# A change to a kernel

A Trainium2 kernel in raw Bass. Each change is traced through the code before it is run; then its result is given, and at the end why.

## The inputs

From the reference program:

~~~python
D_MODEL = 2048
BATCH = 1
SEQ = 256
DEPTH = 1
MLA_HEADS = 16
MLA_QK_DIM = 128
MLA_V_DIM = 128
MLA_Q_RANK = 512
MLA_KV_RANK = 256
IDX_HEADS = 16
IDX_DIM = 64
IDX_TOPK_MAX = 256
Q_BLOCK = 128
GLA_HEADS = 4
GLA_KEY_DIM = D_MODEL // 2
GLA_VAL_DIM = D_MODEL
GLA_GATE_RANK = 16
GLA_GATE_TAU = 16.0
GLA_CHUNK = 64
FFN_HIDDEN = -(-8 * D_MODEL // (3 * 256)) * 256
N_MIXERS = 2
DEEPNORM_ALPHA = (2 * DEPTH) ** 0.25
DEEPNORM_BETA = (8 * DEPTH) ** -0.25
NORM_EPS = 1e-5
kernel_name = "hybrid_dsa_gla_deepnorm"
_drawn_inputs = setup_inputs
def setup_inputs(seed: int = 0) -> dict:
    key = jax.random.key(seed)
    ks = iter(jax.random.split(key, 64))
    def nrm(shape, scale):
        return jax.random.normal(next(ks), shape, jnp.float32) * scale
    def gain(n):
        return 1.0 + nrm((n,), 0.02)
    D, F = D_MODEL, FFN_HIDDEN
    beta = DEEPNORM_BETA
    inp = {"x": nrm((BATCH, SEQ, D), 1.0)}
    inp["l0_w_in"] = nrm((D, MLA_Q_RANK + MLA_KV_RANK + IDX_DIM + IDX_HEADS), D ** -0.5)
    inp["l0_q_norm"] = gain(MLA_Q_RANK)
    inp["l0_kv_norm"] = gain(MLA_KV_RANK)
    inp["l0_w_uq"] = nrm((MLA_Q_RANK, MLA_HEADS * MLA_QK_DIM), MLA_Q_RANK ** -0.5)
    inp["l0_w_qidx"] = nrm((MLA_Q_RANK, IDX_HEADS * IDX_DIM), MLA_Q_RANK ** -0.5)
    inp["l0_w_uk"] = nrm((MLA_HEADS, MLA_QK_DIM, MLA_KV_RANK), MLA_KV_RANK ** -0.5)
    inp["l0_w_uv"] = nrm((MLA_HEADS, MLA_KV_RANK, MLA_V_DIM), MLA_KV_RANK ** -0.5)
    inp["l0_w_out"] = nrm((MLA_HEADS * MLA_V_DIM, D), beta * (MLA_HEADS * MLA_V_DIM) ** -0.5)
    inp["l0_ln1_g"] = gain(D)
    inp["l0_ln1_b"] = nrm((D,), 0.02)
    inp["l0_ffn_gate"] = nrm((D, F), D ** -0.5)
    inp["l0_ffn_up"] = nrm((D, F), D ** -0.5)
    inp["l0_ffn_down"] = nrm((F, D), beta * F ** -0.5)
    inp["l0_ln2_g"] = gain(D)
    inp["l0_ln2_b"] = nrm((D,), 0.02)
    inp["l1_w_in"] = nrm((D, 2 * GLA_KEY_DIM + 2 * GLA_VAL_DIM + GLA_GATE_RANK), D ** -0.5)
    inp["l1_w_gk_up"] = nrm((GLA_GATE_RANK, GLA_KEY_DIM), GLA_GATE_RANK ** -0.5)
    inp["l1_b_gk"] = nrm((GLA_KEY_DIM,), 0.1)
    inp["l1_head_norm"] = gain(GLA_VAL_DIM // GLA_HEADS)
    inp["l1_w_out"] = nrm((GLA_VAL_DIM, D), beta * GLA_VAL_DIM ** -0.5)
    inp["l1_ln1_g"] = gain(D)
    inp["l1_ln1_b"] = nrm((D,), 0.02)
    inp["l1_ffn_gate"] = nrm((D, F), D ** -0.5)
    inp["l1_ffn_up"] = nrm((D, F), D ** -0.5)
    inp["l1_ffn_down"] = nrm((F, D), beta * F ** -0.5)
    inp["l1_ln2_g"] = gain(D)
    inp["l1_ln2_b"] = nrm((D,), 0.02)
    return inp
def setup_inputs(seed=0):
    import zlib
    import numpy as np
    out = dict(_drawn_inputs(seed))
    spreads = {}
    factors = {'l0_q_norm': 5.219,
     'l0_kv_norm': 8.0,
     'l0_ln1_g': 2.674,
     'l0_ln1_b': 2.734,
     'l0_ln2_g': 2.791,
     'l0_ln2_b': 2.75}
    for name, (base, spread) in spreads.items():
        noise = np.random.default_rng([zlib.crc32(name.encode()), seed]).standard_normal(out[name].shape)
        drawn = base * np.exp(spread * noise) if base else spread * noise
        out[name] = __import__('jax').numpy.asarray(drawn.astype(out[name].dtype))
    for name, factor in factors.items():
        out[name] = (out[name] * factor).astype(out[name].dtype)
    return out
~~~

## The kernel

This version passes the check below. Parts that the changes do not touch are left out, as marked.

~~~python
from contextlib import ExitStack
import numpy as np
import concourse.bass as bass
from concourse import mybir
F32 = mybir.dt.float32
F32R = mybir.dt.float32r
ACT = mybir.ActivationFunctionType
ALU = mybir.AluOpType
AX = mybir.AxisListType
P = 128
D = 2048
S = 256
TOK = S // P
KD = D // P
Q_RANK = 512
KV_RANK = 256
IDX_DIM = 64
IDX_HEADS = 16
HEADS = 16
HD = 128
# ... lines 21 to 28 left out
KQ = Q_RANK // P
KV = KV_RANK // P
GH = 4
GROUPS = HEADS // GH
KEYS = S + P
MASKED = 1e30
NOT_CAUSAL = -3.0e38
TAKEN = -3.4e38
NOT_TAKEN = -3.2e38
RAW_ELEMS = 2048
HALF = RAW_ELEMS // 2
RING = 4
IN_COLS = S + W_IN
IN_SLOTS = 7
IN_RING = 3
IN_HELD = 6
IN_CUT = S + Q_RANK
TWO_PARTS = 4
IN_SPLITS = KD + TWO_PARTS
WARM = 5
TURN_AT = 2
R_QIDX = IN_SPLITS // 2
R_GROUP = 12
R_OUT = R_GROUP + 2 * GROUPS
# ... lines 53 to 59 stand in the diff
COL_GROUPS = D // GC
OUT_K = HALF // GC
OUT_HALVES = KD // OUT_K
DOWN_K = (2, 1) * 4 + (2, 2) * 8
# ... lines 64 to 74 stand in the diff
def in_parts(k):
    if k < TWO_PARTS:
        return (2 * k, 0, IN_CUT), (2 * k + 1, IN_CUT, IN_COLS)
    return ((k + TWO_PARTS, 0, IN_COLS),)
def fills(r):
    return (r - R_QIDX) // RING + 1
def layer_kernel(nc, a):
    ctx = ExitStack()
    with ctx:
        def sb(name, shape, dt=F32):
            return ctx.enter_context(nc.sbuf_tensor(name, shape, dt))
        def sem(name):
            return ctx.enter_context(nc.semaphore(name))
        raw = sb("raw", [P, RING, RAW_ELEMS])
        w_hi = sb("w_hi", [P, RING, HALF], F32R)
        w_lo = sb("w_lo", [P, RING, HALF], F32R)
        base_a = nc.sbuf_base
        act_t = sb("act_t", [P, KD, 2, S], F32R)
        base_r = nc.sbuf_base
# ... lines 94 to 96 left out
        low = sb("low", [P, 2, S])
# ... lines 98 to 102 left out
        def at(base):
            offset = [base]
            def place(name, shape, dt=F32):
                t = nc.alloc_sbuf_tensor_at(name, shape, dt, offset=offset[0])
                offset[0] += int(np.prod(shape[1:])) * 4
                return t
            return place
# ... lines 110 to 116 stand in the diff
        top8 = place("top8", [P, TOK, 8])
        place = at(base_a)
        in_hi = place("in_hi", [P, IN_RING, IN_COLS], F32R)
        in_lo = place("in_lo", [P, IN_RING, IN_COLS], F32R)
        place = at(base_r)
        held_hi = place("held_hi", [P, IN_HELD, IN_COLS], F32R)
        held_lo = place("held_lo", [P, IN_HELD, IN_COLS], F32R)
        place = at(base_a)
        out_hi = place("out_hi", [P, RING, HALF], F32R)
        out_lo = place("out_lo", [P, RING, HALF], F32R)
        place = at(base_r + HEADS * 2 * S * 4)
        gu_hi = place("gu_hi", [P, RING, HALF], F32R)
        gu_lo = place("gu_lo", [P, RING, HALF], F32R)
        place = at(base_r)
        down_hi = place("down_hi", [P, RING, HALF], F32R)
        down_lo = place("down_lo", [P, RING, HALF], F32R)
        place = at(base_r)
        o_t = place("o_t", [P, HEADS, 2, S], F32R)
        relu = place("relu", [P, RELU, KEYS])
# ... lines 136 to 141 stand in the diff
        cq_t = place("cq_t", [P, KQ, 2, S], F32R)
        ckv_t = place("ckv_t", [P, KV, 2, S], F32R)
# ... lines 144 to 149 stand in the diff
        ssq = small[:, 0:4]
        rms_v = small[:, 4:8]
        rstd4 = small[:, 8:12]
# ... lines 153 to 161 left out
        acc = ctx.enter_context(nc.psum_tensor("acc", [P, 4, 512], F32))
        tp = ctx.enter_context(nc.psum_tensor("tp", [P, 4, 512], F32))
# ... lines 164 to 174 left out
        lo_done = sem("lo_done")
# ... lines 176 to 184 left out
        proj_t = sem("proj_t")
        c_hi = sem("c_hi")
        c_lo = sem("c_lo")
        in_q_full = sem("in_q_full")
# ... lines 189 to 200 stand in the diff
        qk_full = sem("qk_full")
        neg_done = sem("neg_done")
        min_done = sem("min_done")
# ... lines 204 to 238 left out
        def used_out(g, h):
            n = OUT_HALVES - 1
            return (pe_used, KD - 1 + n * g + h + 1) if h < n else (acc_full, M_OUT + g + 1)
        def used_ffn(tile, j):
            return (pe_used, USED_FFN + 3 * (tile - 1) + j + 1) if j < 3 else (ffn_full, tile + 1)
# ... lines 244 to 255 stand in the diff
            def load(r, slot, dst_elems, src):
                sp.wait_ge(lo_done, AFTER_IN.get(r, 2 * r - 6) if isinstance(r, int) else 2 * r - 6)
                sp.dma_start(raw[:, slot, 0:dst_elems], src).then_inc(raw_full[slot], 16)
            sp.dma_start(raw_in[:, 0, 0:IN_CUT], a["x_w"][0][:, 0:IN_CUT]).then_inc(in_first, 16)
            sp.dma_start(raw_in[:, 0, IN_CUT:IN_COLS], a["x_w"][0][:, IN_CUT:IN_COLS]).then_inc(in_full[0], 16)
            for k in range(1, KD):
                if k >= IN_SLOTS:
                    sp.wait_ge(lo_done, in_parts(k - IN_SLOTS)[-1][0] + 1)
                sp.dma_start(raw_in[:, k % IN_SLOTS, :], a["x_w"][k]).then_inc(in_full[k % IN_SLOTS], 16)
            def rows(dst, first, full):
                for n in range(2):
                    row = a["ln_rows"][first + n:first + n + 1, :].broadcast_to([P, D])
                    sp.dma_start(dst[:, n, :], row).then_inc(full, 16)
# ... lines 269 to 280 left out
            sp.wait_ge(pv_full, HEADS)
# ... lines 282 to 307 left out
        def _(act):
# ... lines 309 to 312 left out
            def hi_in(k):
                slot = k % IN_SLOTS
                for v, c0, c1 in in_parts(k):
# ... lines 316 to 319 left out
                    if k < KD - IN_HELD:
                        if k >= IN_RING:
                            act.wait_ge(pe_used, k - IN_RING + 1)
                        dst = in_hi[:, k % IN_RING, c0:c1]
                    else:
                        dst = held_hi[:, k - KD + IN_HELD, c0:c1]
                    act.activation(dst, raw_in[:, slot, c0:c1], ACT.Copy).then_inc(hi_done, 1)
            def hi_static(v):
# ... lines 328 to 342 stand in the diff
                hi_static(2 * R_QIDX + half)
            def square(n, src, width):
                if n > 0:
                    act.wait_ge(ssq_done, n)
                act.activation(sq[:, 0:width], src, ACT.Square,
# ... lines 348 to 350 left out
            def take_kv(t):
                act.wait_ge(in_kv_full, t + 1)
                act.activation(proj[:, t, c_kv:c_idx + IDX_DIM], acc[:, 2 * t + 1, 0:KV_RANK + IDX_DIM],
                               ACT.Copy).then_inc(proj_done, 1)
                act.activation(proj[:, t, c_idx + IDX_DIM:c_end], acc[:, 2 * t + 1, KV_RANK:W_IN - Q_RANK],
                               ACT.Copy).then_inc(proj_done, 1)
# ... lines 357 to 368 left out
            def c_hi_step(n):
                act.wait_ge(proj_t, n + 1)
                dst = cq_t[:, n, 0, :] if n < KQ else ckv_t[:, n - KQ, 0, :]
                act.activation(dst, tp[:, n % 4, (n // 4) * S:(n // 4 + 1) * S], ACT.Copy,
                               scale=rms_g[:, n:n + 1]).then_inc(c_hi, 1)
            for n in range(KQ):
                c_hi_step(n)
            hi_static(2 * R_QIDX + 2)
            take_kv(1)
# ... lines 378 to 418 stand in the diff
                    act.activation(o_t[:, s - 4, 0, :], tp[:, 3, 0:S], ACT.Copy).then_inc(o_hi, 1)
                if 3 <= s < HEADS + 3:
                    act.wait_ge(pt_full, s - 2)
                    act.activation(prob_t[:, (s - 3) % 2, :], tp[:, 2, 0:KEYS], ACT.Copy).then_inc(pt_done, 1)
                if s < HEADS:
                    for t in range(TOK):
                        act.wait_ge(min_done, 2 * s + t + 1)
                        cols = slice(0, P) if t == 0 else slice(P, KEYS)
# ... lines 427 to 437 stand in the diff
                    act.wait_ge(raw_full[slot], 16 * raw_count)
                act.wait_ge(*used)
                act.activation(w_hi[:, (2 * slot + half) % RING, 0:n], raw[:, slot, first:first + n],
                               ACT.Copy).then_inc(hi_done, 1)
# ... lines 442 to 449 stand in the diff
            def hi_static_to(dst, used, r, half):
                if half == 0:
                    act.wait_ge(raw_full[r % RING], 16 * fills(r))
                if used is not None:
                    act.wait_ge(*used)
                act.activation(dst, raw[:, r % RING, half * HALF:(half + 1) * HALF], ACT.Copy).then_inc(hi_done, 1)
# ... lines 456 to 466 left out
            def turned_hi(t, c):
                act.wait_ge(xt_full, CHUNKS * t + c + 1)
                src = tp[:, c, :].rearrange("p (k s) -> p k s", s=P)
                act.activation(act_t[:, 4 * c:4 * c + 4, 0, t * P:(t + 1) * P], src, ACT.Copy).then_inc(xt_hi, 1)
# ... lines 471 to 528 left out
            for h in range(HELD + RING, len(DOWN_K)):
# ... lines 530 to 532 left out
                act.activation(down_hi[:, h - HELD - RING, 0:DOWN_K[h] * GC],
                               raw[:, h // 2 % RING, h % 2 * HALF:h % 2 * HALF + DOWN_K[h] * GC],
                               ACT.Copy).then_inc(hi_done, 1)
# ... lines 536 to 539 left out
        def _(dve):
            dve.memset(low[:], 0.0).then_inc(warm_set, 1)
            def lo_in(k):
                for v, c0, c1 in in_parts(k):
                    dve.wait_ge(hi_done, v + 1)
                    if k < KD - IN_HELD:
                        hi_, lo_ = in_hi[:, k % IN_RING, c0:c1], in_lo[:, k % IN_RING, c0:c1]
                    else:
                        n = k - KD + IN_HELD
                        hi_, lo_ = held_hi[:, n, c0:c1], held_lo[:, n, c0:c1]
                    dve.tensor_tensor(lo_, raw_in[:, k % IN_SLOTS, c0:c1], hi_, ALU.subtract).then_inc(lo_done, 1)
            def lo_static(v):
                r, half = divmod(v, 2)
# ... lines 553 to 561 stand in the diff
                lo_static(2 * R_QIDX + half)
            def rms_chain(n, width):
                cols = slice(TOK * n, TOK * n + TOK)
                mean, root, inv = rstd4[:, cols], rms_v[:, cols], rms_r[:, cols]
                dve.wait_ge(ssq_done, TOK * n + TOK)
                dve.tensor_scalar(mean, ssq[:, cols], 1.0 / width, EPS, ALU.mult, ALU.add).then_inc(rms_var, 1)
# ... lines 568 to 570 left out
                dve.tensor_tensor(root, inv, inv, ALU.mult).then_inc(rms_inv, 1)
                dve.wait_ge(rms_inv, 4 * n + 2)
                dve.scalar_tensor_tensor(out=root, in0=root, scalar=-0.5, in1=mean, op0=ALU.mult,
                                         op1=ALU.mult).then_inc(rms_inv, 1)
                dve.wait_ge(rms_inv, 4 * n + 3)
                dve.scalar_tensor_tensor(out=mean, in0=root, scalar=1.5, in1=inv, op0=ALU.add,
                                         op1=ALU.mult).then_inc(rms_inv, 1)
                dve.wait_ge(rms_inv, 4 * n + 4)
            def c_lo_step(n):
                dve.wait_ge(c_hi, n + 1)
                hi_, lo_ = (cq_t[:, n, 0, :], cq_t[:, n, 1, :]) if n < KQ else \
                    (ckv_t[:, n - KQ, 0, :], ckv_t[:, n - KQ, 1, :])
                dve.scalar_tensor_tensor(out=lo_, in0=tp[:, n % 4, (n // 4) * S:(n // 4 + 1) * S],
                                         scalar=rms_g[:, n:n + 1], in1=hi_, op0=ALU.mult,
                                         op1=ALU.subtract).then_inc(c_lo, 1)
            rms_chain(0, Q_RANK)
            dve.tensor_scalar(proj[:, 1, 0:Q_RANK], acc[:, 2, :], rstd4[:, 1:2], None,
                              ALU.mult).then_inc(proj_q1_done, 1)
            for n in range(KQ):
                c_lo_step(n)
# ... lines 591 to 603 stand in the diff
                dve.wait_ge(relu_done, h + 1)
# ... lines 605 to 632 stand in the diff
                    dve.wait_ge(top_step, 4 * n)
                for t, cols in blocks:
                    dve.max(top8[:, t, :], src[:, cols]).then_inc(top_step, 1)
# ... lines 636 to 646 stand in the diff
                    dve.tensor_tensor(o_t[:, s - 4, 1, :], tp[:, 3, 0:S], o_t[:, s - 4, 0, :],
                                      ALU.subtract).then_inc(o_lo, 1)
                if s < HEADS:
                    dve.wait_ge(qk_full, s + 1)
                    dve.scalar_tensor_tensor(out=neg_s[:, s % 2, :], in0=tp[:, s % 2, 0:KEYS],
                                             scalar=-ATTN_SCALE, in1=key_bias[:], op0=ALU.mult,
                                             op1=ALU.add).then_inc(neg_done, 1)
# ... lines 654 to 659 left out
                    for t, cols in blocks:
                        dve.tensor_reduce(row_min[:, s % 2, t:t + 1], neg_s[:, s % 2, cols], AX.X, ALU.min)\
                           .then_inc(min_done, 1)
                if s == HEADS:
# ... lines 664 to 683 stand in the diff
                h = (2 * slot + half) % RING
                dve.tensor_tensor(w_lo[:, h, 0:n], raw[:, slot, first:first + n], w_hi[:, h, 0:n],
                                  ALU.subtract).then_inc(lo_done, 1)
            def residual(g, t, m0, n0):
                part = xn[:, t, g * GC:(g + 1) * GC]
                if t == 0:
                    dve.wait_ge(acc_t0_full, m0 - M_OUT + g + 1)
                else:
                    dve.wait_ge(acc_full, m0 + g + 1)
                dve.scalar_tensor_tensor(out=part, in0=part, scalar=ALPHA, in1=acc[:, 2 * (g % 2) + t, :],
                                         op0=ALU.mult, op1=ALU.add).then_inc(res_done, 1)
                dve.wait_ge(res_done, n0 + TOK * g + t + 1)
                dve.bn_stats(stats[:, t, 6 * g:6 * g + 6], part).then_inc(stat_done, 1)
            def lo_to(dst, src_hi, v, slot, half, n=HALF):
                dve.wait_ge(hi_done, v + 1)
                dve.tensor_tensor(dst, raw[:, slot, half * HALF:half * HALF + n], src_hi,
# ... lines 700 to 706 stand in the diff
                    else:
                        lo_loop(v, h % 2, h // 2)
                    if g == COL_GROUPS - 1 and h in (4, 6):
                        residual(g - 1, h // 2 - 2, M_OUT, 0)
                    elif 0 < g < COL_GROUPS - 1 and h in (2, 4):
                        residual(g - 1, h // 2 - 1, M_OUT, 0)
            for j in range(4):
                lo_to(gu_lo[:, j, :], gu_hi[:, j, :], 2 * R_FFN + j, j // 2, j % 2)
            def row_stats(t, n):
# ... lines 716 to 718 left out
                dve.tensor_scalar(ln_v[:, t:t + 1], mean_var[:, 2 * t + 1:2 * t + 2], EPS, None, ALU.add)                   .then_inc(var_done, 1)
# ... lines 720 to 722 left out
            def centre(t, c, rows_, scaled):
                part = xn[:, t, c * 512:(c + 1) * 512]
                dve.scalar_tensor_tensor(out=part, in0=part, scalar=mean_var[:, 2 * t:2 * t + 1],
                                         in1=rows_[:, 0, c * 512:(c + 1) * 512], op0=ALU.subtract,
                                         op1=ALU.mult).then_inc(scaled, 1)
            def shift(t, c, rows_, scaled, done):
                part = xn[:, t, c * 512:(c + 1) * 512]
                dve.wait_ge(scaled, CHUNKS * t + c + 1)
                dve.scalar_tensor_tensor(out=part, in0=part, scalar=ln_r[:, t:t + 1],
                                         in1=rows_[:, 1, c * 512:(c + 1) * 512], op0=ALU.mult,
                                         op1=ALU.add).then_inc(done, 1)
# ... lines 734 to 739 left out
            def turned_lo(t, c):
                dve.wait_ge(xt_hi, CHUNKS * t + c + 1)
                dve.tensor_tensor(act_t[:, 4 * c:4 * c + 4, 1, t * P:(t + 1) * P],
                                  tp[:, c, :].rearrange("p (k s) -> p k s", s=P),
                                  act_t[:, 4 * c:4 * c + 4, 0, t * P:(t + 1) * P], ALU.subtract)                   .then_inc(xt_lo, 1)
# ... lines 745 to 817 left out
        def _(pool):
            pool.memset(table_in[:], 1.0).then_inc(table_set, 1)
            pool.memset(ident[:], 0.0).then_inc(ident_done, 1)
            pool.wait_ge(ident_done, 1)
            pool.affine_select(out=ident[:], in_=ident[:], compare_op=ALU.not_equal, fill=1.0, base=0,
                               pattern=[[-1, P]], channel_multiplier=1).then_inc(ident_done, 1)
# ... lines 824 to 848 stand in the diff
                    pool.tensor_scalar(prob[:, s % 3, cols], prob[:, s % 3, cols],
# ... lines 850 to 864 stand in the diff
            def in_product(k, t, b):
                c0, c1 = ((S, IN_CUT), (IN_CUT, IN_COLS))[b]
                tok = slice(t * P, (t + 1) * P)
                if k < KD - IN_HELD:
                    hi_, lo_ = in_hi[:, k % IN_RING, :], in_lo[:, k % IN_RING, :]
                else:
                    hi_, lo_ = held_hi[:, k - KD + IN_HELD, :], held_lo[:, k - KD + IN_HELD, :]
# ... lines 872 to 875 left out
            def in_wait(k, part):
                parts = in_parts(k)
                if part < len(parts):
                    pe.wait_ge(lo_done, parts[part][0] + 1)
# ... lines 880 to 897 left out
            def turn(t, tiles):
                for n in tiles:
                    last = pe.transpose(tp[:, n % 4, (n // 4) * S + t * P:(n // 4) * S + (t + 1) * P],
                                        proj[:, t, n * P:(n + 1) * P], ident[:])
                    if t == TOK - 1:
                        last.then_inc(proj_t, 1)
# ... lines 904 to 906 left out
            for k in range(first_held, KD):
                if k == first_held + TURN_AT:
                    pe.wait_ge(ident_done, 2)
                    pe.wait_ge(proj_q0_done, 1)
                    pe.wait_ge(proj_q1_done, 1)
                    for t in range(TOK):
# ... lines 913 to 942 stand in the diff
                for t, c0, n in ((0, 0, P), (1, P, S)):
# ... lines 944 to 970 stand in the diff
                for x, part in ((0, parts[0]), (0, parts[1]), (1, parts[0])):
                    last = pe.matmul(acc[:, bank0 + t, :], lhs[:, k, x, t * P:(t + 1) * P],
                                     part[:, w, n * GC:(n + 1) * GC],
                                     start=(start and x == 0 and part is parts[0]), stop=(stop and x == 1))
                return last
            def wide(bank0, lhs, w, k_n, stop):
                def of(t, k, n):
                    return product(bank0, t, lhs, k, (w_hi, w_lo), w, n, k == 0, stop and (k, n) == k_n[-1])
                if stop:
# ... lines 980 to 984 left out
                    last.then_inc(acc_full, 1)
                    return None
                for k, n in k_n:
                    for t in range(TOK):
                        last = of(t, k, n)
                return last
# ... lines 991 to 997 stand in the diff
                    pe.wait_ge(lo_done, 2 * R_OUT + OUT_HALVES * g + h + 1)
                if g == 0:
                    pe.wait_ge(o_lo, ks[-1] + 1)
                end = ks[-1] == KD - 1
# ... lines 1002 to 1020 stand in the diff
                    u = s - 2
                    pe.wait_ge(prob_done, 2 * u + 2)
                    if u >= 1:
                        pe.wait_ge(pt_done, u)
                    for n in range(KEYS // P):
                        last = pe.transpose(tp[:, 2, n * P:(n + 1) * P], prob[:, u % 3, n * P:(n + 1) * P],
                                            ident[:])
                    last.then_inc(pt_full, 1)
                if s >= 3:
                    u = s - 3
                    g, h = divmod(u, GH)
# ... lines 1032 to 1045 stand in the diff
                if t == 1:
                    pe.wait_ge(xt_lo, c + 1)
                for n in range(4):
                    k = 4 * c + n
                    last = pe.transpose(tp[:, c, n * P:(n + 1) * P], xn[:, t, k * P:(k + 1) * P], ident[:])
                last.then_inc(xt_full, 1)
            def last_out_group():
                g = COL_GROUPS - 1
                pe.wait_ge(res_done, TOK * (g - 1))
                for t in range(TOK):
                    for h in range(OUT_HALVES):
                        if t == 0:
                            pe.wait_ge(lo_done, 2 * R_OUT + OUT_HALVES * g + h + 1)
# ... lines 1059 to 1064 left out
                        elif h == OUT_HALVES - 1:
                            last.then_inc(*((acc_t0_full, 1) if t == 0 else (acc_full, 1)))
# ... lines 1067 to 1069 left out
            def first_tile():
                def one(t, up, k):
                    j, e0 = 2 * up + k // 8, (k % 8) * P
                    cols = slice(t * P, (t + 1) * P)
# ... lines 1074 to 1078 left out
                pe.wait_ge(lo_done, 2 * R_FFN + 4)
# ... lines 1080 to 1185 left out
~~~

## The check

Each version is built for the chip and then run in the instruction-level simulator with its race detector on. The run must end, and the outputs must be finite and agree with the reference within bounds. A version can fail by a data race, a semaphore race, a deadlock, NaN or inf, wrong values, a read of memory that it has not written, or a refusal by the build. The simulator fills memory that was never written with NaN and refuses most reads of bytes that still belong to an earlier tile.

## Change 1, to the kernel above

~~~diff
--- before.py
+++ after.py
@@ -53,7 +53,10 @@
 R_FFN = R_OUT + KD
 R_DOWN = R_FFN + 2 * KF
 POOL_NORM = HEADS - GH
-PIECE_AT = (0, 2, 4, 5)
+EARLY = 6
+TILE_AFTER = (6, 10)
+PIECE_OF = {s: s + EARLY for s in range(4 * GROUPS - EARLY)}
+MORE = range(2 * R_GROUP + 4, 2 * R_GROUP + 8)
 RELU = 3
 CHUNKS = D // 512
 GC = 512
@@ -64,11 +67,14 @@
 DOWN_BLOCKS = len(DOWN_K) // 2
 DOWN_K0 = tuple(sum(DOWN_K[:h]) for h in range(len(DOWN_K)))
 HELD = len(DOWN_K) - 2 * RING
-M_QIDX = 0
-M_GROUP = M_QIDX + IDX_HEADS * IDX_DIM // P
-M_PER_GROUP = 2 * GH + TOK
+M_PIECE = (1, 1, 2, 2)
+M_PER_GROUP = sum(M_PIECE)
+M_GROUP = 4
 M_OUT = M_GROUP + GROUPS * M_PER_GROUP
 M_DOWN = M_OUT + COL_GROUPS
+def first_bank(s):
+    g, j = divmod(s, 4)
+    return M_GROUP + M_PER_GROUP * g + sum(M_PIECE[:j])
 USED_FFN = KD - 1 + (OUT_HALVES - 1) * COL_GROUPS
 USED_DOWN = USED_FFN + 3 * (KF - 1)
 AFTER_IN = {R_QIDX: IN_SPLITS - 3, R_QIDX + 1: IN_SPLITS - 2, R_QIDX + 2: IN_SPLITS, R_QIDX + 3: IN_SPLITS}
@@ -110,7 +116,7 @@
         place = at(base_a)
         q_t = place("q_t", [P, 2, GH, S])
         k_t = place("k_t", [P, 2, GH, S])
-        v_n = place("v_n", [P, 2, TOK, GH * HD])
+        v_a = place("v_a", [P, 2, TOK, GH * HD])
         score = place("score", [P, KEYS])
         work = place("work", [P, KEYS])
         key_bias = place("key_bias", [P, KEYS])
@@ -136,6 +142,10 @@
         neg_s = place("neg_s", [P, 2, KEYS])
         prob = place("prob", [P, 3, KEYS])
         prob_t = place("prob_t", [P, 2, KEYS])
+        v_b = place("v_b", [P, TOK, GH * HD])
+        place = at(base_r)
+        more_hi = place("more_hi", [P, 4, HALF], F32R)
+        more_lo = place("more_lo", [P, 4, HALF], F32R)
         place = at(base_r + 2 * IN_HELD * IN_COLS * 4)
         PROJ = Q_RANK + KV_RANK + 2 * IDX_DIM + IDX_HEADS
         proj = place("proj", [P, TOK, PROJ])
@@ -144,6 +154,8 @@
         kidx_t = place("kidx_t", [P, S])
         qidx_t = place("qidx_t", [P, IDX_HEADS * IDX_DIM // P, S])
         sq = place("sq", [P, Q_RANK])
+        not_causal = place("not_causal", [P, KEYS])
+        masked = place("masked", [P, P])
         rms_g = place("rms_g", [P, KQ + KV])
         ln1_rows = at(base_r + (KF * 2 * S - 2 * D) * 4)("ln1_rows", [P, 2, D])
         ln2_rows = at(base_a)("ln2_rows", [P, 2, D])
@@ -189,12 +201,12 @@
         in_kv_full = sem("in_kv_full")
         acc_full = sem("acc_full")
         acc_t0_full = sem("acc_t0_full")
-        low_done = sem("low_done")
-        comb_done = sem("comb_done")
+        taken = sem("taken")
         logits_full = sem("logits_full")
         relu_done = sem("relu_done")
         score_step = sem("score_step")
-        score_masked = sem("score_masked")
+        mask_set = sem("mask_set")
+        mask_done = sem("mask_done")
         top_step = sem("top_step")
         bias_raw = sem("bias_raw")
         bias_done = sem("bias_done")
@@ -244,12 +256,18 @@
         def used_down(g, h):
             n = len(DOWN_K) - 1
             return (pe_used, USED_DOWN + n * g + h + 1) if h < n else (acc_full, M_DOWN + g + 1)
+        def split_place(v):
+            return (more_hi, more_lo) if v in MORE else (w_hi, w_lo)
+        def before_split(v):
+            if v < 2 * R_QIDX + RING or v in MORE:
+                return None
+            return used_static(v - RING if v - RING not in MORE else v - 2 * RING)
+        values = (v_a[:, 0, :, :], v_a[:, 1, :, :], v_b)
         def used_static(v):
             if v < 2 * R_GROUP:
-                return acc_full, 2 * (v - 2 * R_QIDX) + 2
+                return acc_full, v - 2 * R_QIDX + 1
             if v < 2 * R_OUT:
-                g, j = divmod(v - 2 * R_GROUP, 4)
-                return acc_full, M_GROUP + g * M_PER_GROUP + (2, 4, 8, 10)[j]
+                return acc_full, first_bank(v - 2 * R_GROUP + 1)
             return used_out(*divmod(v - 2 * R_OUT, OUT_HALVES))
         @block.sync
         def _(sp):
@@ -328,15 +346,29 @@
                 r, half = divmod(v, 2)
                 if half == 0:
                     act.wait_ge(raw_full[r % RING], 16 * fills(r))
-                if v >= 2 * R_QIDX + RING:
-                    act.wait_ge(*used_static(v - RING))
-                act.activation(w_hi[:, v % RING, :], raw[:, r % RING, half * HALF:(half + 1) * HALF],
+                if before_split(v) is not None:
+                    act.wait_ge(*before_split(v))
+                act.activation(split_place(v)[0][:, v % RING, :], raw[:, r % RING, half * HALF:(half + 1) * HALF],
                                ACT.Copy).then_inc(hi_done, 1)
-            def take_low(m):
+            def take(m, dst):
                 act.wait_ge(acc_full, m + 1)
-                if m >= 2:
-                    act.wait_ge(comb_done, m - 1)
-                act.activation(low[:, m % 2, :], acc[:, m % 4, S:2 * S], ACT.Copy).then_inc(low_done, 1)
+                src = acc[:, m % 4, :]
+                if len(dst.shape) == 3:
+                    src = src.rearrange("p (n s) -> p n s", s=S)
+                act.activation(dst, src, ACT.Copy).then_inc(taken, 1)
+            def take_qidx(m):
+                take(m, qidx_t[:, 2 * m:2 * m + 2, :])
+            def take_piece(s):
+                g, j = divmod(s, 4)
+                m = first_bank(s)
+                if j < 2:
+                    take(m, q_t[:, g % 2, 2 * j:2 * j + 2, :])
+                elif j == 2:
+                    for n in range(2):
+                        take(m + n, k_t[:, g % 2, 2 * n:2 * n + 2, :])
+                else:
+                    for t in range(TOK):
+                        take(m + t, values[g % 3][:, t, :])
             for k in range(KD):
                 hi_in(k)
             for half in range(2):
@@ -378,41 +410,37 @@
             act.wait_ge(rms_var, 2)
             act.activation(rms_v[:, TOK:2 * TOK], rstd4[:, TOK:2 * TOK], ACT.Sqrt).then_inc(rms_sqrt, 1)
             hi_static(2 * R_QIDX + 3)
-            take_low(0)
+            take_qidx(0)
             act.wait_ge(rms_inv, 8)
             for t in range(TOK):
                 act.activation(proj[:, t, c_kv:c_idx], proj[:, t, c_kv:c_idx], ACT.Copy,
                                scale=rstd4[:, TOK + t:TOK + t + 1]).then_inc(proj_done, 1)
-            for m in range(1, M_GROUP):
-                take_low(m)
-                if m % 2 == 1:
-                    hi_static(2 * R_GROUP + m // 2)
-                if m == 4:
-                    for n in range(KQ, KQ + KV):
-                        c_hi_step(n)
-                    act.wait_ge(proj_t, KQ + KV + 1)
-                    act.activation(kidx_t[:], tp[:, 2, S:2 * S], ACT.Copy).then_inc(c_hi, 1)
+            hi_static(2 * R_GROUP)
+            take_qidx(1)
+            hi_static(2 * R_GROUP + 1)
+            for n in range(KQ, KQ + KV):
+                c_hi_step(n)
+            act.wait_ge(proj_t, KQ + KV + 1)
+            act.activation(kidx_t[:], tp[:, 2, S:2 * S], ACT.Copy).then_inc(c_hi, 1)
+            take_qidx(2)
+            hi_static(2 * R_GROUP + 2)
+            take_qidx(3)
             for h in range(IDX_HEADS):
                 act.wait_ge(logits_full, h + 1)
                 if h >= RELU:
                     act.wait_ge(score_step, 2 * (h - RELU + 1))
                 act.activation(relu[:, h % RELU, :], tp[:, h % 4, 0:KEYS], ACT.Relu,
                                scale=IDX_SCALE).then_inc(relu_done, 1)
-            def piece(s):
-                g, j = divmod(s, 4)
-                m0 = M_GROUP + g * M_PER_GROUP
-                if j < 3:
-                    for m in {0: (0, 1), 1: (2, 3), 2: (4, 5, 6, 7)}[j]:
-                        take_low(m0 + m)
-                else:
-                    for t in range(TOK):
-                        m = m0 + 8 + t
-                        act.wait_ge(acc_full, m + 1)
-                        act.activation(v_n[:, g % 2, t, 0:S], acc[:, m % 4, 0:S], ACT.Copy)\
-                           .then_inc(low_done, 1)
-            for s in range(4):
-                piece(s)
-                hi_static(2 * R_GROUP + 4 + s)
+                if h == TILE_AFTER[1] + 2:
+                    take_piece(0)
+                if h == 3:
+                    hi_static(2 * R_GROUP + 3)
+                if h in (6, 9, 12, 15):
+                    hi_static(MORE[h // 3 - 2])
+            for s in range(1, EARLY):
+                take_piece(s)
+            hi_static(2 * R_GROUP + 8)
+            hi_static(2 * R_GROUP + 9)
             for s in range(HEADS + 4):
                 if s >= 4:
                     act.wait_ge(pv_full, s - 3)
@@ -427,11 +455,12 @@
                         act.activation(prob[:, s % 3, cols], neg_s[:, s % 2, cols], ACT.Exp, scale=-1.0,
                                        bias=row_min[:, s % 2, t:t + 1],
                                        accum_out=row_sum[:, s % 2, t:t + 1]).then_inc(exp_done, 1)
-                if s + 4 < HEADS:
-                    piece(s + 4)
-                    hi_static(2 * R_GROUP + 8 + s)
+                if s in PIECE_OF:
+                    take_piece(PIECE_OF[s])
+                if s < 12:
+                    hi_static(2 * R_GROUP + 10 + s)
                 if s in (HEADS, HEADS + 1):
-                    hi_static(2 * R_OUT + 4 + s - HEADS)
+                    hi_static(2 * R_OUT + 6 + s - HEADS)
             def hi_loop(used, raw_count, half, slot, n=HALF, first=None):
                 first = half * n if first is None else first
                 if half == 0:
@@ -442,8 +471,6 @@
             def out_half(h, g):
                 hi_loop(used_out(g, h - 4) if h >= 4 else used_out(g - 1, h + 4), fills(R_OUT + h // 2) + g,
                         h % 2, h // 2)
-            out_half(6, 0)
-            out_half(7, 0)
             with act.Fori(1, COL_GROUPS - 1) as g:
                 for h in range(OUT_HALVES):
                     out_half(h, g)
@@ -553,9 +580,6 @@
                 dve.wait_ge(hi_done, v + 1)
                 dve.tensor_tensor(w_lo[:, v % RING, :], raw[:, r % RING, half * HALF:(half + 1) * HALF],
                                   w_hi[:, v % RING, :], ALU.subtract).then_inc(lo_done, 1)
-            def combine(m, dst):
-                dve.wait_ge(low_done, m + 1)
-                dve.tensor_tensor(dst, acc[:, m % 4, 0:S], low[:, m % 2, :], ALU.add).then_inc(comb_done, 1)
             for k in range(KD):
                 lo_in(k)
             for half in range(2):
@@ -591,13 +615,11 @@
             lo_static(2 * R_QIDX + 2)
             rms_chain(1, KV_RANK)
             lo_static(2 * R_QIDX + 3)
-            for m in range(M_GROUP):
-                combine(m, qidx_t[:, m, :])
-                if m % 2 == 1:
-                    lo_static(2 * R_GROUP + m // 2)
-                if m == 4:
-                    for n in range(KQ, KQ + KV):
-                        c_lo_step(n)
+            lo_static(2 * R_GROUP)
+            lo_static(2 * R_GROUP + 1)
+            for n in range(KQ, KQ + KV):
+                c_lo_step(n)
+            lo_static(2 * R_GROUP + 2)
             w0 = Q_RANK + KV_RANK + 2 * IDX_DIM
             blocks = ((0, slice(0, P)), (1, slice(P, KEYS)))
             for h in range(IDX_HEADS):
@@ -605,28 +627,16 @@
                 for t, cols in blocks:
                     w_idx = proj[:, t, w0 + h:w0 + h + 1]
                     if h == 0:
-                        dve.tensor_scalar(score[:, cols], relu[:, 0, cols], w_idx, None, ALU.mult)\
-                           .then_inc(score_step, 1)
+                        dve.wait_ge(mask_done, 1)
                     else:
                         dve.wait_ge(score_step, 2 * (h - 1) + t + 1)
-                        dve.scalar_tensor_tensor(out=score[:, cols], in0=relu[:, h % RELU, cols], scalar=w_idx,
-                                                 in1=score[:, cols], op0=ALU.mult, op1=ALU.add)\
-                           .then_inc(score_step, 1)
-            def piece(s):
-                g, j = divmod(s, 4)
-                m0 = M_GROUP + g * M_PER_GROUP
-                if j < 2:
-                    for n in range(2):
-                        combine(m0 + 2 * j + n, q_t[:, g % 2, 2 * j + n, :])
-                elif j == 2:
-                    for n in range(GH):
-                        combine(m0 + GH + n, k_t[:, g % 2, n, :])
-                else:
-                    for t in range(TOK):
-                        m = m0 + 2 * GH + t
-                        dve.wait_ge(low_done, m + 1)
-                        dve.tensor_copy(v_n[:, g % 2, t, S:2 * S], acc[:, m % 4, S:2 * S]).then_inc(comb_done, 1)
-            dve.wait_ge(score_masked, 2)
+                    so_far = not_causal if h == 0 else score
+                    dve.scalar_tensor_tensor(out=score[:, cols], in0=relu[:, h % RELU, cols], scalar=w_idx,
+                                             in1=so_far[:, cols], op0=ALU.mult, op1=ALU.add)\
+                       .then_inc(score_step, 1)
+                if h == 7:
+                    lo_static(2 * R_GROUP + 3)
+            dve.wait_ge(score_step, 2 * IDX_HEADS)
             for n in range(TOPK // 8):
                 src = score if n == 0 else work
                 if n > 0:
@@ -636,11 +646,12 @@
                 for t, cols in blocks:
                     dve.wait_ge(top_step, 4 * n + t + 1)
                     dve.match_replace(work[:, cols], top8[:, t, :], src[:, cols], TAKEN).then_inc(top_step, 1)
-                if n in PIECE_AT:
-                    piece(PIECE_AT.index(n))
             dve.wait_ge(top_step, 4 * (TOPK // 8))
             dve.tensor_scalar(key_bias[:], work[:], NOT_TAKEN, MASKED, ALU.is_gt, ALU.mult).then_inc(bias_raw, 1)
-            dve.wait_ge(bias_done, 2)
+            dve.wait_ge(bias_raw, 1)
+            dve.wait_ge(mask_done, 2)
+            dve.tensor_tensor(key_bias[:, 0:P], key_bias[:, 0:P], masked[:], ALU.max).then_inc(bias_done, 1)
+            dve.wait_ge(bias_done, 1)
             for s in range(HEADS + 4):
                 if s >= 4:
                     dve.wait_ge(o_hi, s - 3)
@@ -664,20 +675,20 @@
                     dve.wait_ge(exp_done, 2 * s)
                     dve.wait_ge(prob_done, 2 * (s - 2))
                     dve.reciprocal(row_inv[:, s % 2, :], row_sum[:, (s - 1) % 2, :]).then_inc(inv_done, 1)
-                if 1 <= s <= HEADS - 4:
-                    if s == 1:
-                        dve.wait_ge(lo_done, 2 * R_GROUP + 8)
-                    lo_static(2 * R_GROUP + 7 + s)
+                if s == 0:
+                    dve.wait_ge(lo_done, 2 * R_GROUP + 8)
+                    lo_static(2 * R_GROUP + 8)
+                    lo_static(2 * R_GROUP + 9)
+                elif s <= 12:
+                    lo_static(2 * R_GROUP + 9 + s)
                 if POOL_NORM < s <= HEADS:
                     dve.wait_ge(inv_done, s)
                     dve.wait_ge(prob_done, 2 * (s - 1))
                     for t, cols in blocks:
                         dve.tensor_scalar(prob[:, (s - 1) % 3, cols], prob[:, (s - 1) % 3, cols],
                                           row_inv[:, s % 2, t:t + 1], None, ALU.mult).then_inc(prob_done, 1)
-                if s + 4 < HEADS:
-                    piece(s + 4)
                 if s in (HEADS, HEADS + 1):
-                    lo_static(2 * R_OUT + 4 + s - HEADS)
+                    lo_static(2 * R_OUT + 6 + s - HEADS)
             def lo_loop(v, half, slot, n=HALF, first=None):
                 first = half * n if first is None else first
                 dve.wait_ge(hi_done, v + 1)
@@ -700,7 +711,7 @@
                                   ALU.subtract).then_inc(lo_done, 1)
             dve.wait_ge(xn_full, 16)
             for g in range(COL_GROUPS):
-                for h in range(6 if g == 0 else 0, OUT_HALVES):
+                for h in range(OUT_HALVES if g == 0 else 0, OUT_HALVES):
                     v = 2 * R_OUT + OUT_HALVES * g + h
                     if g == COL_GROUPS - 1 and h < RING:
                         lo_to(out_lo[:, h, :], out_hi[:, h, :], v, h // 2, h % 2)
@@ -824,25 +835,25 @@
             pool.wait_ge(hi_done, IN_SPLITS - IN_HELD)
             pool.dma_start(rms_g[:], a["rms_g_t"]).then_inc(rms_full, 16)
             blocks = ((0, slice(0, P), P), (1, slice(P, KEYS), S))
-            pool.wait_ge(score_step, 2 * IDX_HEADS)
+            pool.memset(not_causal[:], 0.0).then_inc(mask_set, 1)
+            pool.memset(masked[:], 0.0).then_inc(mask_set, 1)
+            pool.wait_ge(mask_set, 2)
             for t, cols, n in blocks:
-                pool.affine_select(out=score[:, cols], in_=score[:, cols], compare_op=ALU.is_ge,
-                                   fill=NOT_CAUSAL, base=t * P, pattern=[[-1, n]], channel_multiplier=1)\
-                    .then_inc(score_masked, 1)
+                half_set = pool.affine_select(out=not_causal[:, cols], in_=not_causal[:, cols],
+                                              compare_op=ALU.is_ge, fill=NOT_CAUSAL, base=t * P,
+                                              pattern=[[-1, n]], channel_multiplier=1)
+            half_set.then_inc(mask_done, 1)
+            pool.affine_select(out=masked[:], in_=masked[:], compare_op=ALU.is_ge, fill=MASKED, base=0,
+                               pattern=[[-1, P]], channel_multiplier=1).then_inc(mask_done, 1)
             def lo_pool(v):
                 pool.wait_ge(hi_done, v + 1)
                 pool.wait_ge(lo_done, v)
                 w = v % RING
-                pool.tensor_tensor(w_lo[:, w, :], raw[:, v // 2 % RING, v % 2 * HALF:(v % 2 + 1) * HALF],
-                                   w_hi[:, w, :], ALU.subtract).then_inc(lo_done, 1)
-            for v in range(2 * R_GROUP + 4, 2 * R_GROUP + 7):
+                pool.tensor_tensor(more_lo[:, w, :], raw[:, v // 2 % RING, v % 2 * HALF:(v % 2 + 1) * HALF],
+                                   more_hi[:, w, :], ALU.subtract).then_inc(lo_done, 1)
+            pool.wait_ge(score_step, 2 * IDX_HEADS)
+            for v in MORE:
                 lo_pool(v)
-            pool.wait_ge(bias_raw, 1)
-            for t, cols, n in blocks:
-                pool.affine_select(out=key_bias[:, cols], in_=key_bias[:, cols], compare_op=ALU.is_ge,
-                                   fill=MASKED, base=t * P, pattern=[[-1, n]], channel_multiplier=1)\
-                    .then_inc(bias_done, 1)
-            lo_pool(2 * R_GROUP + 7)
             for s in range(POOL_NORM):
                 pool.wait_ge(inv_done, s + 1)
                 for t, cols, n in blocks:
@@ -850,15 +861,6 @@
                                        row_inv[:, (s + 1) % 2, t:t + 1], None, ALU.mult).then_inc(prob_done, 1)
         @block.tensor
         def _(pe):
-            def pair(bank, w, e0, rhs, start, stop):
-                wh = w_hi[:, w, e0:e0 + P]
-                wl = w_lo[:, w, e0:e0 + P]
-                if start:
-                    pe.matmul(acc[:, bank, :], wh, rhs, start=True, stop=False)
-                    return pe.matmul(acc[:, bank, 0:S], wl, rhs[:, 0, :], start=False, stop=False,
-                                     skip_group_check=True)
-                pe.matmul(acc[:, bank, 0:S], wl, rhs[:, 0, :], start=False, stop=False, skip_group_check=True)
-                return pe.matmul(acc[:, bank, :], wh, rhs, start=False, stop=stop)
             pe.wait_ge(warm_set, 1)
             for _ in range(WARM):
                 pe.matmul(tp[:, 0, 0:S], low[:, 0, 0:P], low[:, 1, :], start=True, stop=True)
@@ -913,30 +915,58 @@
                         turn(t, range(KQ))
                 last = in_product(k, 1, 1)
                 last.then_inc(*((pe_used, 1) if k < KD - 1 else (in_kv_full, 1)))
-            def project(v, tiles, kts, act_tiles, m0):
-                w = v % RING
-                pe.wait_ge(lo_done, v + 1)
-                for n in range(tiles):
-                    m = m0 + n
+            def tile_of(v, n, kts, act_tiles, m, half):
+                hi_, lo_ = split_place(v)
+                out = acc[:, m % 4, half * S:(half + 1) * S]
+                if half == 0:
                     if m >= 4:
-                        pe.wait_ge(comb_done, m - 3)
+                        pe.wait_ge(taken, m - 3)
                     elif m % 2 == 1:
                         pe.wait_ge(proj_done, m + 1)
-                    for k in range(kts):
-                        if m == 0:
-                            pe.wait_ge(c_lo, k + 1)
-                        last = pair(m % 4, w, (n * kts + k) * P, act_tiles[:, k, :, :], k == 0, k == kts - 1)
+                for k in range(kts):
+                    if m == 0:
+                        pe.wait_ge(c_lo, k + 1)
+                    e0 = (n * kts + k) * P
+                    for x, part in ((0, hi_), (0, lo_), (1, hi_)):
+                        last = pe.matmul(out, part[:, v % RING, e0:e0 + P], act_tiles[:, k, x, :],
+                                         start=(half == 0 and k == 0 and x == 0 and part is hi_),
+                                         stop=(k == kts - 1 and x == 1), skip_group_check=True)
+                if half == 1:
                     last.then_inc(acc_full, 1)
             for half in range(4):
-                project(2 * R_QIDX + half, 2, KQ, cq_t, M_QIDX + 2 * half)
+                v = 2 * R_QIDX + half
+                pe.wait_ge(lo_done, v + 1)
+                for n in range(2):
+                    tile_of(v, n, KQ, cq_t, half, n)
                 if half == 1:
                     pe.wait_ge(proj_done, 3 * TOK)
                     for t in range(TOK):
                         turn(t, range(KQ, KQ + KV + 1))
+            def piece(s, tiles=range(4)):
+                j = s % 4
+                m = first_bank(s)
+                v = 2 * R_GROUP + s
+                pe.wait_ge(lo_done, v + 1)
+                if j < 3:
+                    for n in tiles:
+                        if j < 2 and n < 2:
+                            tile_of(v, n, KQ, cq_t, m, n)
+                        elif j == 2:
+                            tile_of(v, n, KV, ckv_t, m + n // 2, n % 2)
+                    return
+                hi_, lo_ = split_place(v)
+                for t in range(TOK):
+                    pe.wait_ge(taken, m + t - 3)
+                    steps = [(k, x, wp) for k in range(KV) for x, wp in ((0, hi_), (0, lo_), (1, hi_))]
+                    for n, (k, x, wp) in enumerate(steps):
+                        last = pe.matmul(acc[:, (m + t) % 4, :], ckv_t[:, k, x, t * P:(t + 1) * P],
+                                         wp[:, v % RING, k * 512:(k + 1) * 512], start=(n == 0),
+                                         stop=(n == len(steps) - 1))
+                    last.then_inc(acc_full, 1)
             pe.wait_ge(c_hi, KQ + KV + 1)
             pe.wait_ge(c_lo, KQ + KV)
             for h in range(IDX_HEADS):
-                pe.wait_ge(comb_done, h // 2 + 1)
+                pe.wait_ge(taken, h // 4 + 1)
                 if h >= 4:
                     pe.wait_ge(relu_done, h - 3)
                 rows = slice(IDX_DIM * (h % 2), IDX_DIM * (h % 2) + IDX_DIM)
@@ -944,27 +974,9 @@
                     last = pe.matmul(tp[:, h % 4, c0:c0 + n], qidx_t[rows, h // 2, t * P:(t + 1) * P],
                                      kidx_t[rows, 0:n], start=True, stop=True)
                 last.then_inc(logits_full, 1)
-            def piece(s):
-                g, j = divmod(s, 4)
-                m0 = M_GROUP + g * M_PER_GROUP
-                v = 2 * R_GROUP + s
-                if j < 2:
-                    project(v, 2, KQ, cq_t, m0 + 2 * j)
-                elif j == 2:
-                    project(v, GH, KV, ckv_t, m0 + GH)
-                else:
-                    w = v % RING
-                    pe.wait_ge(lo_done, v + 1)
-                    for t in range(TOK):
-                        m = m0 + 2 * GH + t
-                        pe.wait_ge(comb_done, m - 3)
-                        steps = [(k, x, wp) for k in range(KV) for x, wp in ((0, w_hi), (0, w_lo), (1, w_hi))]
-                        for n, (k, x, wp) in enumerate(steps):
-                            last = pe.matmul(acc[:, m % 4, :], ckv_t[:, k, x, t * P:(t + 1) * P],
-                                             wp[:, w, k * 512:(k + 1) * 512], start=(n == 0),
-                                             stop=(n == len(steps) - 1))
-                        last.then_inc(acc_full, 1)
-            for s in range(4):
+                if h in TILE_AFTER:
+                    piece(0, (TILE_AFTER.index(h),))
+            for s in range(1, EARLY):
                 piece(s)
             pe.wait_ge(relu_done, IDX_HEADS)
             def product(bank0, t, lhs, k, parts, w, n, start, stop):
@@ -991,7 +1003,7 @@
             def out_k(ks, g):
                 h = ks[0] // OUT_K
                 if ks[0] == 0 and g <= 1:
-                    pe.wait_ge(comb_done, M_OUT - 2 + 2 * g)
+                    pe.wait_ge(taken, M_OUT - 2 + 2 * g)
                 elif ks[0] == 0:
                     pe.wait_ge(res_done, TOK * (g - 1))
                 if ks[0] % OUT_K == 0:
@@ -1002,19 +1014,20 @@
                 last = wide(2 * (g % 2), o_t, h % RING, [(k, k % OUT_K) for k in ks], end)
                 if ks[-1] % OUT_K == OUT_K - 1 and not end:
                     last.then_inc(pe_used, 1)
-            out_parts = {12: (0,), 13: (1,), 14: (2,), 15: (3,), 16: (4,), 17: (5, 6), 18: (7,)}
+            out_parts = {10: (0,), 11: (1,), 12: (2,), 13: (3,), 14: (4, 5), 15: (6, 7), 16: (8,), 17: (9,),
+                         18: (10, 11)}
             for s in range(HEADS + 3):
                 if s < HEADS:
                     g, h = divmod(s, GH)
-                    pe.wait_ge(comb_done, M_GROUP + g * M_PER_GROUP + 2 * GH)
+                    pe.wait_ge(taken, first_bank(4 * g + 3))
                     if s >= 2:
                         pe.wait_ge(neg_done, s - 1)
                     for t, c0, n in ((0, 0, P), (1, P, S)):
                         last = pe.matmul(tp[:, s % 2, c0:c0 + n], q_t[:, g % 2, h, t * P:(t + 1) * P],
                                          k_t[:, g % 2, h, 0:n], start=True, stop=True)
                     last.then_inc(qk_full, 1)
-                if s + 4 < HEADS:
-                    piece(s + 4)
+                if s in PIECE_OF:
+                    piece(PIECE_OF[s])
                 for k in out_parts.get(s, ()):
                     out_k((k,), 0)
                 if 2 <= s < HEADS + 2:
@@ -1032,14 +1045,14 @@
                     pe.wait_ge(pt_done, u + 1)
                     if u >= 1:
                         pe.wait_ge(o_lo, u)
-                    pe.wait_ge(comb_done, M_GROUP + (g + 1) * M_PER_GROUP)
-                    v_h = [v_n[:, g % 2, t, h * HD:(h + 1) * HD] for t in range(TOK)]
+                    pe.wait_ge(taken, first_bank(4 * g + 4))
+                    v_h = [values[g % 3][:, t, h * HD:(h + 1) * HD] for t in range(TOK)]
                     pe.matmul(tp[:, 3, 0:P], v_h[0], prob_t[:, u % 2, 0:P], start=True, stop=True)
                     pe.matmul(tp[:, 3, P:S], v_h[0], prob_t[:, u % 2, P:2 * P], start=True, stop=False)
                     pe.matmul(tp[:, 3, P:S], v_h[1], prob_t[:, u % 2, 2 * P:3 * P], start=False,
                               stop=True).then_inc(pv_full, 1)
             for g in range(COL_GROUPS - 1):
-                for k in range(8 if g == 0 else 0, KD, OUT_K):
+                for k in range(12 if g == 0 else 0, KD, OUT_K):
                     out_k(range(k, k + OUT_K), g)
             def turn_in(t, c):
                 pe.wait_ge(x1_done, CHUNKS * t + c + 1)
~~~

### Trace

**Step 1. Hunks in order.**
- Constants: EARLY=6, TILE_AFTER, PIECE_OF (s→s+6 for s=0..9), MORE=range(28,32), M_GROUP=4, M_PER_GROUP=6, so M_OUT=28; `first_bank`.
- Buffers: v_n becomes v_a plus v_b; more_hi/more_lo at base_r; not_causal and masked in the scratch area.
- Semaphores: taken, mask_set, mask_done replace low_done, comb_done, score_masked.
- `split_place`, `before_split`, `used_static` redefine split slots and their waits.
- ACT: `take` copies whole banks; hi_static calls move earlier; the peeled `out_half(6,0)`, `(7,0)` go.
- DVE: combine and piece go; mask added into score; key_bias max; lo_static moves.
- Pool: masks built up front; lo_pool into more_lo.
- PE: half-bank `tile_of`, early pieces, `out_parts` starting at s=10, tail from k=12.

**Step 2. Space and overlays.** more_hi and more_lo take 2·4·1024·4 = 32768 bytes, exactly o_t's 16·2·256·4. Does o_t overwrite live splits? o_t is first written at ACT s=4 after `pv_full` 1, which PE raises at s=3. PE reads the last MORE split (v=31, piece 7) at s=1, and matmuls complete in program order. v_b: 32768 + relu 4608 + neg_s 3072 + prob 4608 + prob_t 3072 + 4096 = 52224, below proj's offset 2·6·1104·4 = 52992. Both fit.

**Step 3. Reuse of q_t, k_t, v.** Piece 8 (group 2, q slot 0, heads 0,1) is taken at ACT s=2 after acc_full from PE s=2; those heads were read at PE s=0,1. Piece 9 is issued at PE s=3 behind the head-3 product. Piece 15 writes values[0] after PE s=9, while group 0's values are read through s=6. The program order of the matmuls covers these.

**Step 4. Banks and `taken`.** In `tile_of`, half 0 waits `taken >= m-3`, so the bank's former holder m-4 has been copied. A single `start` per bank clears the zero region; half 1 finds its bits clear and overwrites, as the Trainium skill's PSUM page describes for groups with disjoint columns. For out_k(0) at PE s=10, `taken >= 26` covers m=24,25 in banks 0,1. `taken` reaches 26 at ACT s=8 (piece 14). That holds.

**Step 5. Masks.** Both memsets are awaited through mask_set 2. Only the second not_causal select carries mask_done. Does that leave block 0 open? Each Pool core works its own partitions in order, and the GPSIMD page has completion wait for all eight cores, so the later select's increment follows the earlier select's work on each core. Whether the race detector accepts this is not shown. key_bias gets `max` with masked over 0:P after mask_done 2. The value of TOPK is on a left-out line, so whether block 1 can dispense with its second mask rests on it.

**Step 6. Order of splits.** ACT produces hi 24, 25, 26, then 27 at h=3, 28..31 at h=6,9,12,15, then 32, 33, then `hi_static(2 * R_GROUP + 10 + s)` = 34..45 for s=0..11, and 46, 47 at s=16,17. DVE produces lo 24..27, Pool 28..31 (each waiting `lo_done >= v`), DVE 32, 33 at s=0 after lo_done 32, then 33+s up to 45 at s=12, then 46, 47. The sequences agree.

**Step 7. Waits of the moved hi_static, early part.** v=32: v-4=28 is in MORE, so used_static(24): acc_full 5, met by piece 0. v=35 (s=1): used_static(27): acc_full 10, piece 3. v=36 (s=2): used_static(32): first_bank(9)=17, which is piece 8 at PE s=2. v=40 (s=6): piece 12 at PE s=6. v=43 (s=9): piece 15 at PE s=9. PE reaches its piece at step s before that step's transposes, and needs from ACT only work of step s-1 or earlier at that point. These advance.

**Step 8. How far can PE run past ACT?** PE at step s waits `pe.wait_ge(pt_done, u)` with u=s-2. ACT raises pt_done once per step from s=3, so after its pt copy at step s the count is s-2. With ACT held in step s at its hi_static, PE can finish step s, enter step s+1, do the qk product and out_k there, and then stops at the transposes, which need pt_done = s-1.

**Step 9. v=44 and v=45.** OUT_K = 1024/512 = 2 and OUT_HALVES = 8.
- v=44, at ACT s=10: used_static(40) = used_out(0,0) = pe_used ≥ 16. pe_used stands at 15 after the input products. out_k raises it when `ks[-1] % OUT_K == OUT_K - 1`, so k=1 makes 16. `out_parts` puts k=1 at PE s=11, before that step's transposes. lo_done 41 is available from DVE s=7. This is just reachable.
- v=45, at ACT s=11: used_static(41) = used_out(0,1) = pe_used ≥ 15+1+1 = 17. That needs k=3, which `out_parts` puts at `13: (3,)`.

Can PE reach s=13 while ACT stands in s=11? ACT's pt copy at s=11 brings pt_done to 9. PE s=11 has u=9, needs 9, and passes. PE s=12 does qk for head 12 and out_k(2), which raises nothing since 2 % 2 = 0. Then u=10 needs `pt_done >= 10`. The tenth increment is the ACT copy in s=12, behind the blocked hi_static(45) on the same in-order queue. PE cannot pass to s=13, so pe_used stays at 16.

**Step 10. Is there another source?** Could something else raise pe_used, or the wait be skipped? v=45 is at least 24 and not in MORE, and 41 is not in MORE, so before_split returns (pe_used, 17). The pieces raise acc_full, not pe_used. The input products raise pe_used once per k<15, matching ACT's `k - IN_RING + 1` waits and the KD-1 base in used_out. In the old code v=45 was split at s=17, after k=3 at PE s=15; the move to s=11 ran ahead of `out_parts`.

**Step 11. Remaining places.** v=46 at s=16 would need k=5 (PE s=14) and v=47 at s=17 k=7 (PE s=15); both would be met. The removed peeled halves 46, 47 are covered there, and DVE's g=0 range is empty to match.

**Step 12. Weighing.** The circular wait is fixed by program order: ACT s=11 waits for pe_used 17 from PE s=13, and PE s=12 waits for pt_done 10 from ACT s=12. It holds on every schedule. The mask increment in Step 5 is only a doubtful race. The forecast is a deadlock in the attention loop.

Verdict before the run: it deadlocks (chance of passing: 4 in 100).

### Result

The version deadlocked.

~~~text
DeadlockException: Deadlock detected!
simulate(): machine quiescent with 27 timeline(s) still parked — deadlock:
  core 0 I-1691: parked on SemWait { wait: SyncWait { sync_type: semaphore, id: 155, ant_name: Some("o_hi"), wait_mode: sem_ge_imm, wait_value: Some(9), wait_reg: None }, receive_overhead_ns: 7 }
  core 0 I-2350: parked on SemWait { wait: SyncWait { sync_type: semaphore, id: 150, ant_name: Some("inv_done"), wait_mode: sem_ge_imm, wait_value: Some(12), wait_reg: None }, receive_overhead_ns: 35 }
  core 0 I-3318: parked on SemWait { wait: SyncWait { sync_type: semaphore, id: 153, ant_name: Some("pt_done"), wait_mode: sem_ge_imm, wait_value: Some(10), wait_reg: None }, receive_overhead_ns: 29 }
  core 0 I-5415: parked on SemWait { wait: SyncWait { sync_type: semaphore, id: 120, ant_name: Some("lo_done"), wait_mode: sem_ge_reg, wait_value: None, wait_reg: Some("SP_tmp_172") }, receive_overhead_ns: 0 }
[cut]
~~~

## Trying a fix

Step 9 found this: `pt_done` 10 is PE's wait at s=12; `o_hi` 9 (DVE) and `inv_done` 12 (Pool) follow. ACT's `pe_used` 17 wait lies in the cut part, likely. Raising `pe_used` at s=12, before the transposes, keeps the early split.

~~~diff
--- before.py
+++ after.py
@@ -1015,5 +1015,5 @@
                 if ks[-1] % OUT_K == OUT_K - 1 and not end:
                     last.then_inc(pe_used, 1)
-            out_parts = {10: (0,), 11: (1,), 12: (2,), 13: (3,), 14: (4, 5), 15: (6, 7), 16: (8,), 17: (9,),
+            out_parts = {10: (0,), 11: (1,), 12: (2, 3), 14: (4, 5), 15: (6, 7), 16: (8,), 17: (9,),
                          18: (10, 11)}
             for s in range(HEADS + 3):
~~~

With k=3 at PE s=12, `pe_used` reaches 17 before the wait for `pt_done` 10, so ACT leaves s=11. Its inputs are ready: `o_lo` 4 comes from DVE s=7 and split 41 from DVE s=8. Splits 46 and 47 still find k=5 and k=7 finished. The risk is a fault later in the run, or in the block 1 mask resting on TOPK, that the deadlock hid; neither outweighs the closed cycle. Chance of passing: 86 in 100.

The patched version passed the check.

The pass confirms that k=2 and k=3 both at PE s=12 open the cycle, and shows no later fault in the simulator; the patched version was not run on a chip. It is a cure: `before_split(45)` still waits for the same count. The early splits all stay; only the even spacing of k=2 and k=3 goes. Splitting 45 at ACT s=12 would be another place, which no run tested.

## Why change 1 failed

A wait on an in-order queue can end only if, up to its increment, the awaited engine needs from the waiting engine, directly or through a third engine, only signals given before the wait. `before_split` sets the count, and `out_parts` sets the PE step that raises it. Before the change, split 45 stood at ACT s=17 and k=3 at PE s=15, so the product lay behind. A chip would hang too (not run): the Trainium skill's overview has engines synchronise only through semaphores, and this cycle holds on every timing.

The trace in hindsight. Step 9 decided it, with step 8 supplying the one-step lead of PE over ACT; both hold when recounted, and so does step 10.

Step 5 left two doubts: the single `mask_done` increment over two selects, and the value of TOPK on a left-out line. The patch changes neither, and the patched version passes, so no race is reported over the increment, and the outputs agree with the reference without a second mask on block 1. The line that sets TOPK is still not printed, and neither point was tried on a chip. Step 11's two waits, 18 from k=5 and 19 from k=7, recount correctly and are unchanged in the patched version.

To carry over. When a wait, here that of a buffer refill, is moved earlier in one engine's program, find the place at which the other engine raises the awaited count, and check that up to there it needs from the waiting engine, directly or through a third engine, only what is signalled before the wait.
